# A change to a kernel

A Trainium2 kernel in raw Bass. Each change is traced through the code before it is run; then its result is given, and at the end why.

## The inputs

From the reference program:

~~~python
D_MODEL = 1024
BATCH = 1
SEQ = 512
DEPTH = 1
CHUNK = 64
Q_BLOCK = 64
ROPE_THETA = 500000.0
EPS = 1e-6
A_HEADS = 8
A_HEAD_DIM = 64
A_WIDTH = A_HEADS * A_HEAD_DIM
IDX_HEADS = 16
IDX_DIM = 64
TOPK_MAX = 256
B_HEADS = 4
B_HEAD_DIM = 128
B_WIDTH = B_HEADS * B_HEAD_DIM
CONV_WIDTH = 4
IN_SIZES = (
    A_WIDTH, A_WIDTH, A_WIDTH, A_WIDTH,
    IDX_HEADS * IDX_DIM, IDX_DIM, IDX_HEADS,
    B_WIDTH, B_WIDTH, B_WIDTH, B_WIDTH, B_WIDTH,
    B_HEADS, B_HEADS,
    D_MODEL, D_MODEL,
)
N_IN = sum(IN_SIZES)
kernel_name = 'hybrid_dsa_mlstm_gated_merge'
_drawn_inputs = setup_inputs
def setup_inputs(seed: int = 0) -> dict:
    key = jax.random.key(seed)
    ks = jax.random.split(key, 12)
    f32 = jnp.float32
    x = jax.random.normal(ks[0], (BATCH, SEQ, D_MODEL), f32)
    norm_g = 1.0 + 0.05 * jax.random.normal(ks[1], (DEPTH, D_MODEL), f32)
    w_in = jax.random.normal(ks[2], (DEPTH, D_MODEL, N_IN), f32) * D_MODEL ** -0.5
    conv_w = jax.random.normal(ks[3], (DEPTH, CONV_WIDTH, 2 * B_WIDTH), f32) * CONV_WIDTH ** -0.5
    conv_b = 0.02 * jax.random.normal(ks[4], (DEPTH, 2 * B_WIDTH), f32)
    b_igate = 0.1 * jax.random.normal(ks[5], (DEPTH, B_HEADS), f32)
    b_fgate = 3.0 + 3.0 * jax.random.uniform(ks[6], (DEPTH, B_HEADS), f32)
    head_norm_g = 1.0 + 0.05 * jax.random.normal(ks[7], (DEPTH, B_WIDTH), f32)
    w_branch_a = jax.random.normal(ks[8], (DEPTH, A_WIDTH, D_MODEL), f32) * A_WIDTH ** -0.5
    w_branch_b = jax.random.normal(ks[9], (DEPTH, B_WIDTH, D_MODEL), f32) * B_WIDTH ** -0.5
    w_out = jax.random.normal(ks[10], (DEPTH, D_MODEL, D_MODEL), f32) * D_MODEL ** -0.5
    final_norm_g = 1.0 + 0.05 * jax.random.normal(ks[11], (D_MODEL,), f32)
    return {'x': x, 'norm_g': norm_g, 'w_in': w_in, 'conv_w': conv_w, 'conv_b': conv_b,
            'b_igate': b_igate, 'b_fgate': b_fgate, 'head_norm_g': head_norm_g,
            'w_branch_a': w_branch_a, 'w_branch_b': w_branch_b, 'w_out': w_out,
            'final_norm_g': final_norm_g}
def setup_inputs(seed=0):
    import zlib
    import numpy as np
    out = dict(_drawn_inputs(seed))
    spreads = {}
    factors = {'conv_b': 8.0, 'b_igate': 8.0, 'head_norm_g': 3.752}
    for name, (base, spread) in spreads.items():
        noise = np.random.default_rng([zlib.crc32(name.encode()), seed]).standard_normal(out[name].shape)
        drawn = base * np.exp(spread * noise) if base else spread * noise
        out[name] = __import__('jax').numpy.asarray(drawn.astype(out[name].dtype))
    for name, factor in factors.items():
        out[name] = (out[name] * factor).astype(out[name].dtype)
    return out
~~~

## The kernel

This version passes the check below. Parts that the changes do not touch are left out, as marked.

~~~python
from contextlib import ExitStack
import concourse.bass as bass
from concourse import mybir
ALU = mybir.AluOpType
ACT = mybir.ActivationFunctionType
F32 = mybir.dt.float32
F32R = mybir.dt.float32r
I32 = mybir.dt.int32
P = 128
D_MODEL = 1024
SEQ = 512
CHUNK = 64
EPS = 1e-6
A_HEADS, A_DIM = 8, 64
IDX_HEADS, IDX_DIM = 16, 64
LINE = 256
B_HEADS, B_DIM = 4, 128
CONV_WIDTH = 4
TOPK = min(256, SEQ // 4)
ROPE_THETA = 500000.0
ROT = A_DIM // 4
ROWS = 64
HALF = ROT // 2
WIDTH = 512
TILES = SEQ // P
KT = D_MODEL // P
KW = WIDTH // P
SIZES = (("aq", 512), ("ak", 512), ("av", 512), ("az", 512), ("iq", 1024), ("ik", 64), ("iw", 16),
         ("bq", 512), ("bk", 512), ("bv", 512), ("bz", 512), ("bo", 512), ("bi", 4), ("bf", 4),
         ("ga", 1024), ("gb", 1024))
COL = {}
N_IN = 0
for _name, _size in SIZES:
    COL[_name] = N_IN
    N_IN += _size
SMALL_A = IDX_DIM + IDX_HEADS
SMALL = SMALL_A + 2 * B_HEADS
GROUPS = ("iq0", "iq1", "aq", "ak", "bq", "bk", "bv", "av", "bo", "bz", "az")
GROUP_COL = {"iq0": COL["iq"], "iq1": COL["iq"] + WIDTH, **{n: COL[n] for n in GROUPS[2:]}}
CHAN_GROUPS = ("bq", "bk")
TURNED = ("aq", "ak")
UNITS = [("small", 0)] + [(g, j) for g in GROUPS for j in ((3, 2, 1) if g in ("iq0", "iq1") else range(TILES))]
UNIT = {u: n for n, u in enumerate(UNITS)}
N_IQ = 6
STAGED = [u for u in UNITS if u[0] in ("iq0", "iq1")]
TURNS = [(g, b) for g in TURNED for b in range(KW)]
SLOT = 1024
N_SMALL_SLOTS = 1
GATE0 = N_SMALL_SLOTS + 4 * len(GROUPS)
OUT0 = GATE0 + 3 * KT
N_SLOTS = OUT0 + KT
POOL_ROUNDS = (0, 1)
LAG = 2
WARM = 13
DVE_SLOTS = (3, OUT0 + 2, OUT0 + 4, OUT0 + 6, OUT0 + 7)
RAW = 3
EARLY = 4
LAST_PLACE = OUT0 + KT - 2
LATE0 = OUT0 + KT - 3
SPLIT = 7
SHARED_SQUARE = 2
RELUS = 2
def group_slot(g):
    return N_SMALL_SLOTS + 4 * GROUPS.index(g)
SCORES = [(i, h) for i in (3, 2, 1) for h in range(IDX_HEADS)]
ATTN = [(i, h) for h in range(A_HEADS) for i in range(TILES)]
PAIR = 2 * TILES
Q_HI, Q_LO = 3, 4
def first_quarter(g):
    return 4 * [u[0] for u in UNITS].index(g)
def score_place(s):
    return first_quarter("iq1") + 4 + (4 * s) // 5
def attn_place(s):
    return first_quarter("bo") + 7 + s
SPLIT_AT = {attn_place(TILES * h - 6) if h > 1 else first_quarter("bo") + 2 * h: h for h in range(A_HEADS)}
def plan():
    at = {}
    def put(p, *job):
        at.setdefault(p, []).append(job)
    first = {g: first_quarter(g) for g in GROUPS}
    put(first["iq0"], "small_tok")
    put(first["iq0"] + 3, "ik_chan")
    put(first["iq0"] + 8, "gate_rows")
    put(first["iq1"] + 3, "gate_cols")
    for n, u in enumerate(STAGED):
        put(4 * UNIT[u] + 4 + 2, "stage_chan", n)
    for k in range(4):
        put(first["ak"] + k, "swap", k)
        put(first["ak"] + 30 + k, "swap", KW + k)
    for m, p in enumerate((6, 12, 18, 24, 40, 45, 50, 55)):
        put(first["ak"] + p, "turn", m)
    for b, p in enumerate((48, 51, 55, 59)):
        put(first["ak"] + p, "parts", b)
    for s in range(len(SCORES)):
        put(score_place(s), "score", s)
    for h in range(B_HEADS):
# ... lines 97 to 126 left out
SIDE, FIRST = plan()
OUT_UNITS = [(i, s, slice(s * WIDTH, (s + 1) * WIDTH)) for i in range(TILES) for s in range(2)][:-1] + \
    [(TILES - 1, 1, slice(WIDTH, WIDTH + WIDTH // 2)), (TILES - 1, 2, slice(WIDTH + WIDTH // 2, 2 * WIDTH))]
SHARE = 640
RING_OF = {"small_tok": "tr", "ik_chan": "tr", "gate_rows": "tr", "gate_cols": "tr", "stage_chan": "tr",
           "probs_chan": "tr", "sums_chan": "tr", "out_b_chan": "tr",
           "score": "q", "qk_b": "q", "qk_a": "q", "pv_b": "o", "pv_a": "o", "kt_b": "tr", "state_b": "o"}
NOT_PE = ("scales_in", "scales", "decay_b", "swap", "turn", "parts", "rec", "spread", "o_scale", "gate_hi", "gate_lo")
def fills():
    n = {"tr": 0, "q": 0, "o": 0}
    last = {}
    bank, before, order = {}, {}, {}
    for job in [job for p in sorted(SIDE) for job in SIDE[p] if job[0] not in NOT_PE]:
        order[job] = len(order)
        ring = RING_OF[job[0]]
        bank[job] = n[ring] % 2
        before[job] = last.get((ring, bank[job]))
        n[ring] += 1
        last[(ring, bank[job])] = job
    return bank, before, order
BANK, BEFORE, ORDER = fills()
LAST_TR = [max((job for job in ORDER if RING_OF[job[0]] == "tr" and BANK[job] == b), key=ORDER.get) for b in range(2)]
OUT_ORDER = [("out_b_chan", j) for j in range(TILES)]
ROUNDS = TOPK // 8
# ... lines 151 to 163 left out
TOPK_AT = round_plan()
NO_KEY = -3.0e38
TAKEN = -3.3e38
BETWEEN = -3.15e38
MASKED = -1.0e30
ROOT_SEED = 0x5F3759DF
def hybrid_kernel(nc, x, norm_g, w_in, conv_w, conv_b, b_igate, b_fgate, head_norm_g,
                  w_branch_a, w_branch_b, w_out, final_norm_g, ident_d, rope_d, out):
    ctx = ExitStack()
    with ctx:
        def sem(name):
            return ctx.enter_context(nc.semaphore(name))
        top = [(nc.sbuf_base + LINE - 1) // LINE * LINE]
        def zone(size):
            at = top[0]
            top[0] += size
            return at
        def at(name, shape, dt, offset):
            return nc.alloc_sbuf_tensor_at(name, shape, dt, offset=offset)
# ... lines 183 to 196 left out
        z_g2 = zone(8256)
        h_hi = at("h_hi", [P, KT, SEQ], F32R, z_hhi)
        h_lo = at("h_lo", [P, KT, SEQ], F32R, z_hlo)
        w_raw = at("w_raw", [P, RAW, SLOT], F32, z_raw)
        w_hi = at("w_hi", [P, SPLIT, SLOT], F32R, z_whi)
        w_lo = at("w_lo", [P, SPLIT, SLOT], F32R, z_wlo)
        o = [z_const]
        def const(name, shape, dt=F32):
            size = 4
            for n in shape[1:]:
                size *= n
            t = at(name, shape, dt, o[0])
            o[0] += (size + 31) // 32 * 32
            assert o[0] <= z_const + 3488
            return t
# ... lines 212 to 244 left out
        neg_m_d = nc.dram_tensor("neg_m_d", (B_HEADS, SEQ), F32).ap()
        rec_d = nc.dram_tensor("rec_d", (A_HEADS, SEQ), F32).ap()
# ... lines 247 to 262 left out
        x_tok = at("x_tok", [P, TILES, D_MODEL], F32, z_c)
        small_chan = at("small_chan", [SMALL, SEQ], F32, z_c)
        ik_twice = at("ik_twice", [P, TILES, P], F32, z_c + 4096)
        f_row = at("f_row", [B_HEADS, SEQ], F32, z_c + 6144)
# ... lines 267 to 284 left out
        conv_acc = at("conv_acc", [P, 2, SEQ], F32, z_h)
        probs = [at("probs0", [P, SEQ], F32, z_h), at("probs1", [P, SEQ], F32, z_f + 14336)]
        probs_t = at("probs_t", [P, (TILES + 2) * SEQ], F32, z_h + 2048)
        gated = at("gated", [P, 2, WIDTH], F32, z_e)
        assert z_b == z_a + 18432
        w_early = at("w_early", [P, SLOT], F32, z_e)
        w_late = [at(f"w_late{n}", [P, SLOT], F32, place)
                  for n, place in enumerate((z_a + 16384, z_a + 20480, z_h + 8192))]
        x_norm = at("x_norm", [P, TILES, D_MODEL], F32, z_f)
        iq_parts = at("iq_parts", [P, 2, IDX_HEADS // 2, 3 * P], F32R, z_f)
        assert z_g1 == z_f + 16384
        qk_b = at("qk_b", [P, 2 * B_HEADS, SEQ], F32, z_f)
        ob_hi = at("ob_hi", [P, KW, SEQ], F32R, z_a)
        ob_lo = at("ob_lo", [P, KW, SEQ], F32R, z_a + 8192)
        v_b = at("v_b", [P, TILES, B_HEADS, B_DIM + 1], F32, z_g1 + LINE - 64)
        o_at = at("o_at", [P, KW, SEQ], F32, z_g1)
        cell = at("cell", [P, TILES, B_HEADS, B_DIM + 1], F32, z_g2)
        sig = at("sig", [P, 2, 2, WIDTH], F32, z_g2)
        prod = at("prod", [P, 2, 2, WIDTH], F32, z_g1)
        x_again = at("x_again", [P, TILES, D_MODEL], F32, z_hhi)
        final_row = at("final_row", [P, D_MODEL], F32, z_a + 8192)
        w_last = [at("w_last_hi", [P, SLOT], F32R, z_f), at("w_last_lo", [P, SLOT], F32R, z_f + 4096)]
        y_tok = at("y_tok", [P, 2, D_MODEL], F32, z_hlo)
        y_norm = at("y_norm", [P, 2, D_MODEL], F32, z_hlo + 8192)
        square = at("square", [P, 2, WIDTH], F32, z_g1)
        pj = [ctx.enter_context(nc.psum_tensor(f"pj{b}", [P, WIDTH], F32)) for b in range(2)]
        tr = [ctx.enter_context(nc.psum_tensor(f"tr{b}", [P, WIDTH], F32)) for b in range(2)]
        qb = [ctx.enter_context(nc.psum_tensor(f"qb{b}", [P, WIDTH], F32)) for b in range(2)]
        ob = [ctx.enter_context(nc.psum_tensor(f"ob{b}", [P, WIDTH], F32)) for b in range(2)]
        start_banks = [pj[0], pj[1], tr[0], tr[1], qb[0], qb[1], ob[0], ob[1]]
        BANKS = {"tr": tr, "q": qb, "o": ob}
        x_in = [sem(f"x_in{j}") for j in range(TILES)]
        const_in = sem("const_in")
        late_in = sem("late_in")
        norm_row_in = sem("norm_row_in")
        final_row_in = sem("final_row_in")
        x_again_in = sem("x_again_in")
        raw_in = [sem(f"raw_in{r}") for r in range(RAW + N_SLOTS - LATE0 + 1)]
        hi_made = sem("hi_made")
        hi_by_pool = sem("hi_by_pool")
        lo_by_pool = sem("lo_by_pool")
        lo_by_dve = sem("lo_by_dve")
        slot_used = sem("slot_used")
        x_squared = sem("x_squared")
        x_root = sem("x_root")
        x_scaled = sem("x_scaled")
        x_rstd = sem("x_rstd")
        x_half_squared = sem("x_half_squared")
        x_half_scaled = sem("x_half_scaled")
        x_turned = sem("x_turned")
        h_hi_made = sem("h_hi_made")
        h_lo_made = sem("h_lo_made")
        unit_full = sem("unit_full")
        unit_out = sem("unit_out")
        side_done = sem("side_done")
        ik_ready = sem("ik_ready")
        ik_hi_made = sem("ik_hi_made")
        ik_lo_made = sem("ik_lo_made")
        v_ones_made = sem("v_ones_made")
        rows_read = sem("rows_read")
        gate_in = sem("gate_in")
        gate_ln = sem("gate_ln")
        gate_logs = sem("gate_logs")
        rows_ready = sem("rows_ready")
        neg_m_made = sem("neg_m_made")
        neg_m_kept = sem("neg_m_kept")
        neg_m_spread = sem("neg_m_spread")
        gate_tok_made = sem("gate_tok_made")
        en_made = sem("en_made")
        blank_made = sem("blank_made")
        rope_made = sem("rope_made")
        swap_in = sem("swap_in")
        sin_made = sem("sin_made")
        cos_made = sem("cos_made")
        turned = sem("turned")
        k_hi_made = sem("k_hi_made")
        k_lo_made = sem("k_lo_made")
        k_in_bank = sem("k_in_bank")
        rotated = sem("rotated")
        part_hi_made = sem("part_hi_made")
        part_lo_made = sem("part_lo_made")
        q_hi_made = sem("q_hi_made")
        q_lo_made = sem("q_lo_made")
# ... lines 368 to 419 left out
        stored = [sem(f"stored{b}") for b in range(2)]
        dve_step = sem("dve_step")
        act_step = sem("act_step")
        pool_step = sem("pool_step")
        block = ctx.enter_context(nc.Block())
        def slot_pos(n):
            if n < GATE0:
                return n % SPLIT
            if n < OUT0:
                return (GATE0 + 3 * ((n - GATE0) // 3 % 2) + (n - GATE0) % 3) % SPLIT
            if n == LAST_PLACE:
                return SPLIT
            return (n - OUT0 + GATE0 + 6 - (n > LAST_PLACE)) % SPLIT
        def split_slot(n):
            p = slot_pos(n)
            return (w_last[0][:, :], w_last[1][:, :]) if p == SPLIT else (w_hi[:, p, :], w_lo[:, p, :])
        def raw_place(n):
            if n == EARLY:
                return RAW + N_SLOTS - LATE0
            return n % RAW if n < LATE0 else RAW + n - LATE0
        def raw_before(n):
            for m in range(n - 1, -1, -1):
                if raw_place(m) == raw_place(n):
                    return m
            return None
        def raw_slot(n):
            if n == EARLY:
                return w_early[:, :]
            return w_raw[:, n % RAW, :] if n < LATE0 else w_late[n - LATE0][:, :]
        def slot_before(n):
            for m in range(n - 1, -1, -1):
                if slot_pos(m) == slot_pos(n):
                    return m
            return None
        def out_bank(m):
            ring = [pj[(len(UNITS) + s) % 2] for s in range(2)] + tr
            return ring[m % 4]
        def wait_lo(eng, n):
            if n in DVE_SLOTS:
                eng.wait_ge(lo_by_dve, DVE_SLOTS.index(n) + 1)
            else:
                eng.wait_ge(lo_by_pool, sum(1 for m in range(n + 1) if m not in DVE_SLOTS))
        def wait_hi(eng, n):
            if n in POOL_ROUNDS:
                eng.wait_ge(hi_by_pool, POOL_ROUNDS.index(n) + 1)
            else:
                eng.wait_ge(hi_made, sum(1 for m in range(n + 1) if m not in POOL_ROUNDS))
        def remainder(eng, n):
            wait_hi(eng, n)
            m = slot_size(n)
            hi, lo = split_slot(n)
            eng.tensor_tensor(lo[:, 0:m], raw_slot(n)[:, 0:m], hi[:, 0:m].bitcast(F32), ALU.subtract).then_inc(lo_by_dve if n in DVE_SLOTS else lo_by_pool, 1)
        def slot_size(n):
            return KT * SMALL if n == 0 else SLOT
        def bank_of(job):
            return BANKS[RING_OF[job[0]]][BANK[job]]
        def wait_full(eng, job):
            eng.wait_ge(side_done, ORDER[job] + 1)
        def wait_read(eng, job):
            kind = job[0]
            if kind == "small_tok":
                eng.wait_ge(ik_ready, 1)
            elif kind == "ik_chan":
                eng.wait_ge(ik_lo_made, 1)
            elif kind == "gate_rows":
                eng.wait_ge(rows_read, 2)
                eng.wait_ge(rope_made, 4)
            elif kind == "gate_cols":
                eng.wait_ge(gate_tok_made, 1)
            elif kind == "stage_chan":
                eng.wait_ge(part_lo_made, 2 * job[1] + 2)
            elif kind == "score":
                eng.wait_ge(relu_made, job[1] + 1)
            elif kind == "qk_b":
                eng.wait_ge(sp_made, job[1] + 1)
            elif kind == "kt_b":
                eng.wait_ge(k_tok_made, job[1] + 1)
            elif kind == "state_b":
                eng.wait_ge(state_made, job[1] + 1)
            elif kind == "pv_b":
                eng.wait_ge(cell_made, 2 * job[1] + job[2] + 1)
            elif kind == "qk_a":
                eng.wait_ge(z_made, job[1] + 1)
# ... lines 503 to 529 left out
        def wait_slot_used(eng, n):
            if n < N_SMALL_SLOTS:
                eng.wait_ge(unit_full, 1)
            elif n < GATE0:
# ... lines 534 to 536 left out
                else:
                    eng.wait_ge(unit_full, max(u for u, v in enumerate(UNITS) if v[0] == GROUPS[g]) + 1)
            elif n < OUT0:
                c, q = divmod(n - GATE0, 3)
# ... lines 541 to 544 left out
        def part(job, e):
            g, j = STAGED[job[1]]
            same, other = slice(e * A_DIM, (e + 1) * A_DIM), slice((1 - e) * A_DIM, (2 - e) * A_DIM)
            src = bank_of(job)[same, :].rearrange("p (b t) -> p b t", t=P)
            b0 = 0 if g == "iq0" else 4
            cols = slice((j - 1) * P, j * P)
            return src, iq_parts[same, e, b0:b0 + 4, cols], iq_parts[other, e, b0:b0 + 4, cols]
        def k_part(b, e):
            same, other = slice(e * A_DIM, (e + 1) * A_DIM), slice((1 - e) * A_DIM, (2 - e) * A_DIM)
            return tr[b % 2][same, :], k_chan[same, b, :], k_parts[same, e, b, :], k_parts[other, e, b, :]
        def turned_rows(g, b):
            return (q_a if g == "aq" else k_chan)[:, b, :]
        def turned_block(s):
            i, h = ATTN[s]
            if h % 2 == 0:
                return probs_t[:, 0:(i + 1) * SEQ].rearrange("p (j n) -> p j n", n=SEQ)[:, :, i * P:(i + 1) * P]
            first = (TILES - i) * SEQ
            return probs_t[:, first:first + (i + 1) * (SEQ + P)].rearrange("p (j n) -> p j n", n=SEQ + P)[:, :, 0:P]
        def turned_keys(e, j):
            first = j * (SEQ + P) if e == 0 else (TILES - j) * SEQ
            return probs_t[:, first:first + SEQ - j * P]
        def gated_bank(b):
            return pj[UNIT[("az", b)] % 2] if b < KW - 1 else bank_of(("pv_a", b))
        def unit_slots(u):
            g, j = UNITS[u]
            if g == "small":
                return []
            n = group_slot(g) + 4
            if g in ("iq0", "iq1"):
                return {3: [n, n + 1], 2: [n + 2], 1: [n + 3]}[j]
            if g == "az":
                return [n + j] if j < 3 else []
            return [n + j]
        def slots_quarter(u):
            if u == UNIT[("iq0", 3)]:
                return 0
            return 1 if u + 1 < len(UNITS) and UNITS[u + 1][0] != UNITS[u][0] else -1
        @block.sync
        def _(sp):
# ... lines 584 to 589 left out
            def load(n):
                r = raw_place(n)
                if n < LATE0 and raw_before(n) is not None:
                    wait_lo(sp, raw_before(n))
                raw = raw_slot(n)
                if n == 0:
                    small = raw[:, 0:KT * SMALL].rearrange("p (k n) -> p k n", n=SMALL)
                    sp.dma_start(small[:, :, 0:SMALL_A], w_in_k[:, :, COL["ik"]:COL["ik"] + SMALL_A])\
                        .then_inc(raw_in[r], 16)
                    sp.dma_start(small[:, :, SMALL_A:SMALL], w_in_k[:, :, COL["bi"]:COL["bi"] + 2 * B_HEADS])\
                        .then_inc(raw_in[r], 16)
                elif n < GATE0:
# ... lines 602 to 620 left out
                    sp.wait_ge(zt_made, 2 * TILES)
                    for late in range(LATE0, N_SLOTS):
                        load(late)
                load(n)
                if n == RAW - 1:
                    sp.dma_start(rope[:, :, :, :], rope_d.rearrange("(t p) a d -> p t a d", p=P)).then_inc(late_in, 16)
                    sp.dma_start(gate_bias[:, 0:B_HEADS], b_igate.partition_broadcast(P)).then_inc(late_in, 16)
                    sp.dma_start(gate_bias[:, B_HEADS:2 * B_HEADS], b_fgate.partition_broadcast(P)).then_inc(late_in, 16)
                    sp.dma_start(conv_b_col[:, :], conv_b).then_inc(late_in, 16)
                    sp.dma_start(conv_w_col[:, :, :], conv_w).then_inc(late_in, 16)
                if n == group_slot("ak"):
                    sp.wait_ge(neg_m_made, 1)
                    sp.dma_start(neg_m_d, neg_m[:, :]).then_inc(neg_m_kept, 16)
                if n == group_slot("ak") + 1:
                    sp.wait_ge(neg_m_kept, 16)
                    wait_full(sp, ("gate_cols",))
                    for h in range(B_HEADS):
                        sp.dma_start(neg_m_all[:, h, :], neg_m_d[h].partition_broadcast(P)).then_inc(neg_m_spread, 16)
                if n == group_slot("bo"):
                    wait_full(sp, ("gate_rows",))
                    sp.dma_start(norm_b_row[:, :], head_norm_g.partition_broadcast(P)).then_inc(norm_row_in, 16)
            wait_slot_used(sp, OUT0 - 2)
            sp.dma_start(x_again[:, :, :], x_t).then_inc(x_again_in, 16)
            sp.wait_ge(branch_full, 2 * KT)
            sp.dma_start(final_row[:, :], final_norm_g.partition_broadcast(P)).then_inc(final_row_in, 16)
            out_t = out.rearrange("(t p) d -> p t d", p=P)
            for i in range(TILES):
                sp.wait_ge(y_scaled, i + 1)
                sp.dma_start(out_t[:, i, 0:SHARE], y_norm[:, i % 2, 0:SHARE]).then_inc(stored[i % 2], 16)
            for b in range(2):
                sp.wait_ge(stored[b], 32 * TILES // 2)
        def raw_count(n):
            def dmas(m):
                return 2 if m == 0 or (GATE0 <= m < OUT0 and (m - GATE0) % 3 == 2) else 1
            return 16 * sum(dmas(m) for m in range(n + 1) if raw_place(m) == raw_place(n))
        @block.gpsimd
        def _(pool):
            steps = [2]
            lo_count = [0]
            def pool_remainder(n):
                lo_count[0] += 1
                remainder(pool, n)
            def step(ins):
                steps[0] += 1
                ins.then_inc(pool_step, 1)
                pool.wait_ge(pool_step, steps[0])
            pool.memset(one_col[:, :], 1.0)
            pool.memset(eps_col[:, 0:1], EPS)
            pool.memset(eps_col[:, 1:2], 4 * EPS).then_inc(eps_made, 1)
            pool.memset(mask0, 0.0).then_inc(pool_step, 1)
            pool.wait_ge(pool_step, 1)
            pool.memset(mask0[0:CHUNK, CHUNK:P], MASKED).then_inc(pool_step, 1)
            pool.memset(gate_l[:, :, :], 0.0)
            pool.memset(two_rows[:, :], 0.0)
            pool.memset(cos_t[:, :], 1.0)
            pool.memset(sin_t[:, :], 0.0)
            pool.memset(swapped[:, :, :], 0.0).then_inc(blank_made, 1)
            def side(p):
                if p == first_quarter("bo"):
                    wait_full(pool, ("pv_b", B_HEADS - 1, 1))
                    pool.wait_ge(lo_by_pool, sum(1 for m in range(group_slot("bz") + 1) if m not in DVE_SLOTS))
                    for e in range(2):
                        other = slice((1 - e) * A_DIM, (2 - e) * A_DIM)
                        pool.memset(q_lo[other, e::2, :].bitcast(F32), 0.0).then_inc(q_lo_zeroed, 1)
                        pool.wait_ge(q_lo_zeroed, e + 1)
                if p in SPLIT_AT:
                    h = SPLIT_AT[p]
                    same = slice(h % 2 * A_DIM, (h % 2 + 1) * A_DIM)
                    pool.wait_ge(q_hi_made, h + 1)
                    if h % 2:
                        pool.wait_ge(lo_by_pool, lo_count[0])
                        if p // 4 > UNIT[("bz", 0)]:
                            pool.wait_ge(gated_b_made, p // 4 - UNIT[("bz", 0)])
                    hi = q_twice[same, h % Q_HI, :]
                    pool.tensor_tensor(q_lo[same, h % Q_LO, :], q_a[same, h // 2, :], hi.bitcast(F32),
                                       ALU.subtract).then_inc(q_lo_made, 1)
                    pool.wait_ge(q_lo_made, h + 1)
                for job in SIDE.get(p, []):
                    if job[0] == "turn":
                        m = job[1]
                        g, b = TURNS[m]
                        pool.wait_ge(rope_made, 4)
                        pool.wait_ge(swap_in, 64 * (TURNED.index(g) + 1))
# ... lines 704 to 714 left out
            for n in range(N_SMALL_SLOTS + 4):
                if n in POOL_ROUNDS:
                    pool.wait_ge(raw_in[raw_place(n)], raw_count(n))
                    m = slot_size(n)
                    pool.tensor_copy(split_slot(n)[0][:, 0:m], raw_slot(n)[:, 0:m]).then_inc(hi_by_pool, 1)
                if n not in DVE_SLOTS:
                    pool_remainder(n)
            def inverse_root():
# ... lines 723 to 736 left out
            def gated_cell(j):
                ring = gated[:, j % 2, :].rearrange("p (h d) -> p h d", d=B_DIM)
                pool.wait_ge(zg_scaled, j + 1)
                pool.wait_ge(b_normed, j + 1)
                pool.tensor_tensor(ring, ring, cell[:, j, :, 0:B_DIM], ALU.mult).then_inc(gated_b_made, 1)
            for u, (g, j) in enumerate(UNITS):
                if UNITS[u - 1][0] == "bz":
                    gated_cell(UNITS[u - 1][1])
# ... lines 745 to 763 left out
            for c in range(KT):
                for n in range(GATE0 + 3 * (c + 1), GATE0 + 3 * (c + 2)):
                    if n not in DVE_SLOTS:
                        pool_remainder(n)
                if c == KT - 1:
                    for n in range(OUT0 + 3, N_SLOTS):
                        if n not in DVE_SLOTS:
                            pool_remainder(n)
                pool.wait_ge(m_hi_made, c + 1)
                pool.tensor_tensor(m_lo[:, c, :], prod[:, c % 2, 0, :], m_hi[:, c, :].bitcast(F32), ALU.subtract)\
                    .then_inc(m_lo_made, 1)
        @block.scalar
        def _(act):
            steps = [0]
            def link(ins):
                steps[0] += 1
                ins.then_inc(act_step, 1)
                act.wait_ge(act_step, steps[0])
# ... lines 782 to 801 left out
            def round_slot(n):
                act.wait_ge(raw_in[raw_place(n)], raw_count(n))
                if n == LAST_PLACE:
                    act.wait_ge(branch_full, 2 * KT - 1)
                elif slot_before(n) is not None:
                    wait_slot_used(act, slot_before(n))
                m = slot_size(n)
                act.activation(split_slot(n)[0][:, 0:m], raw_slot(n)[:, 0:m], ACT.Copy).then_inc(hi_made, 1)
            act.wait_ge(const_in, 32)
            for k in range(KT):
                act.wait_ge(x_turned, k + 1)
                act.activation(h_hi[:, k, :], start_banks[k][:, :], ACT.Copy, scale=norm_col[:, k:k + 1])\
                    .then_inc(h_hi_made, 1)
            round_slot(2)
            round_slot(3)
            def job_side(job):
# ... lines 818 to 844 left out
                elif kind == "parts":
# ... lines 846 to 855 left out
                    for e in range(2):
                        _, src, hi, _ = k_part(b, e)
                        act.activation(hi, src, ACT.Copy).then_inc(k_hi_made, 1)
                elif kind == "stage_chan":
                    wait_full(act, job)
                    for e in range(2):
                        src, hi, _ = part(job, e)
                        act.activation(hi, src, ACT.Copy).then_inc(part_hi_made, 1)
                elif kind == "score":
                    s = job[1]
# ... lines 866 to 949 left out
            def evacuate(u):
# ... lines 951 to 954 left out
                if g == "small":
                    act.activation(small_chan[:, :], src[0:SMALL, :], ACT.Copy).then_inc(done, 1)
                    round_slot(4)
                elif g in TURNED:
# ... lines 959 to 988 left out
            def split_queries(h):
                e = h % 2
                same, other = slice(e * A_DIM, (e + 1) * A_DIM), slice((1 - e) * A_DIM, (2 - e) * A_DIM)
                if h == 0:
                    wait_full(act, ("pv_b", B_HEADS - 1, 1))
                if h >= Q_HI:
                    wait_full(act, ("qk_a", TILES * (h - Q_HI + 1) - 1))
                act.wait_ge(turned, KW)
                act.activation(q_twice[same, h % Q_HI, :], q_a[same, h // 2, :], ACT.Copy).then_inc(q_hi_made, 1)
                act.activation(q_twice[other, h % Q_HI, :], q_a[same, h // 2, :], ACT.Copy).then_inc(q_doubled, 1)
            def normalise(j):
                if j == 0:
                    act.wait_ge(b_shift, 1)
                for h in range(B_HEADS):
                    c = cell[:, j, h, 0:B_DIM]
                    ins = act.activation(c, c, ACT.Identity, scale=b_rstd[:, j, h:h + 1], bias=b_mean_neg[:, j, h:h + 1])
                ins.then_inc(b_normed, 1)
            def silu_conv(b):
                act.wait_ge(conv_done, b + 1)
                act.activation(qk_b[:, b, :], conv_acc[:, b % 2, :], ACT.Silu).then_inc(qk_b_ready, 1)
            for u, (g, j) in enumerate(UNITS):
                if slots_quarter(u) < 0:
                    for n in unit_slots(u):
# ... lines 1012 to 1027 left out
            for c in range(KT):
# ... lines 1029 to 1046 left out
                act.activation(m_hi[:, c, :], prod[:, c % 2, 0, :], ACT.Copy).then_inc(m_hi_made, 1)
            for m, (i, piece, cols) in enumerate(OUT_UNITS):
                width = cols.stop - cols.start
                act.wait_ge(y_added, m + 1)
# ... lines 1051 to 1067 left out
        def _(dve):
            steps = [0]
            def link(ins):
                steps[0] += 1
                ins.then_inc(dve_step, 1)
                dve.wait_ge(dve_step, steps[0])
# ... lines 1074 to 1088 left out
            for k in range(KT):
                dve.wait_ge(h_hi_made, k + 1)
                dve.scalar_tensor_tensor(out=h_lo[:, k, :], in0=start_banks[k][:, :], scalar=norm_col[:, k:k + 1],
                                         in1=h_hi[:, k, :].bitcast(F32), op0=ALU.mult, op1=ALU.subtract)\
                    .then_inc(h_lo_made, 1)
            remainder(dve, 3)
            dve.wait_ge(late_in, 16 * 5)
            def rotate_from_bank(dst, src, cos, sin):
                heads = src.rearrange("p h (a d) -> p h a d", d=HALF)
                dve.tensor_tensor(heads[:, :, 2:4, :], heads[:, :, 1::-1, :],
                                  sin.rearrange("p h (a d) -> p h a d", d=HALF), ALU.mult)
                link(dve.tensor_tensor(dst[..., 0:ROT], src[..., 0:ROT], cos, ALU.mult))
                return dve.tensor_tensor(dst[..., 0:ROT], src[..., ROT:2 * ROT], dst[..., 0:ROT], ALU.add)
            def absolute(dst, src):
                return dve.scalar_tensor_tensor(out=dst, in0=src, scalar=-1.0, in1=src, op0=ALU.mult, op1=ALU.max)
            log_f = gate_l[:, :, 32:32 + B_HEADS]
            def small(job):
                wait_full(dve, job)
                v = bank_of(job)[:, 0:TILES * SMALL].rearrange("p (t n) -> p t n", n=SMALL)
                gates, keys = v[:, :, SMALL_A:SMALL], v[:, :, 0:IDX_DIM]
                link(dve.tensor_tensor(gates, gates, gate_bias[:, :].unsqueeze(1).to_broadcast([P, TILES, 2 * B_HEADS]),
                                       ALU.add))
# ... lines 1111 to 1127 left out
            def forget_log():
                dve.wait_ge(gate_ln, 1)
                dve.tensor_tensor(log_f, log_f, gate_t[:, :, :], ALU.subtract)\
                    .then_inc(gate_logs, 1)
            def rows(job):
# ... lines 1133 to 1136 left out
                dve.wait_ge(rows_read, 1)
                dve.tensor_tensor(a_row, bank_of(job)[0:B_HEADS, :], f_row[:, :], ALU.subtract)\
                    .then_inc(rows_read, 1)
                dve.wait_ge(rows_read, 2)
                link(dve.tensor_tensor_scan(max_row[:, :], a_row, a_row, 0.0, ALU.max, ALU.max))
                dve.tensor_scalar(neg_m[:, :], max_row[:, :], -1.0, None, ALU.mult).then_inc(neg_m_made, 1)
                dve.scalar_tensor_tensor(out=nm_row, in0=max_row[:, :], scalar=-1.0, in1=f_row[:, :],
                                         op0=ALU.mult, op1=ALU.subtract).then_inc(rows_ready, 1)
            def score_step(job):
                s = job[1]
# ... lines 1147 to 1161 left out
            def top_round(i, r):
                w = (i + 1) * P
                acc = score[:, i - 1, 0:w]
                link(dve.max(top8[:, i, :], acc))
                link(dve.match_replace(acc, top8[:, i, :], acc, TAKEN))
                if r == ROUNDS - 1:
                    link(dve.tensor_scalar(acc, acc, BETWEEN, MASKED, ALU.is_gt, ALU.mult))
            def conv(b):
                u = UNIT[("bq", 0)] + b
                dve.wait_ge(unit_out, u + 1)
                for t in range(CONV_WIDTH - 1):
                    late = CONV_WIDTH - 1 - t
                    acc = conv_acc[:, b % 2, late:SEQ]
                    ins = dve.scalar_tensor_tensor(
                        out=acc, in0=pj[u % 2][:, 0:SEQ - late],
                        scalar=conv_w_col[:, b, t:t + 1], in1=acc, op0=ALU.mult, op1=ALU.add)
                    if t < CONV_WIDTH - 2:
                        link(ins)
                ins.then_inc(conv_done, 1)
            def job_side(job):
# ... lines 1182 to 1190 left out
                elif kind == "ik_chan":
                    dve.wait_ge(ik_hi_made, 1)
                    dve.tensor_tensor(ik_lo[:, :], bank_of(job)[:, :], ik_hi[:, :].bitcast(F32), ALU.subtract)\
                        .then_inc(ik_lo_made, 1)
                elif kind == "parts":
                    b = job[1]
                    for e in range(2):
                        src, _, hi, lo = k_part(b, e)
                        dve.wait_ge(k_in_bank, b + 1)
                        dve.wait_ge(k_hi_made, 2 * b + e + 1)
                        dve.tensor_tensor(lo, src, hi.bitcast(F32), ALU.subtract).then_inc(k_lo_made, 1)
                elif kind == "stage_chan":
                    for e in range(2):
                        src, hi, lo = part(job, e)
                        dve.wait_ge(part_hi_made, 2 * job[1] + e + 1)
                        dve.tensor_tensor(lo, src, hi.bitcast(F32), ALU.subtract).then_inc(part_lo_made, 1)
                elif kind == "score":
                    score_step(job)
# ... lines 1209 to 1219 left out
                elif kind == "scales_in":
# ... lines 1221 to 1224 left out
                    dve.tensor_tensor(chunk_w[:, 0:n, :], gate_tok[:, 0, 0:n, :], ends[:, 0:n, :], ALU.add)
                    dve.tensor_tensor(chunk_w[:, n:2 * n - 1, :], ends[:, 1:n, :], ends[:, 0:n - 1, :], ALU.subtract)\
                        .then_inc(chunk_w_in, 1)
                elif kind == "state_b":
# ... lines 1229 to 1271 left out
                elif kind == "gate_lo":
                    b = job[1]
                    dve.wait_ge(oa_hi_made, b + 1)
                    dve.tensor_tensor(oa_lo[:, b, :], gated_bank(b)[:, :], oa_hi[:, b, :].bitcast(F32), ALU.subtract)\
                        .then_inc(oa_lo_made, 1)
                elif kind == "out_b_chan":
# ... lines 1278 to 1280 left out
                    dve.scalar_tensor_tensor(
                        out=ob_lo[:, :, j * P:(j + 1) * P], in0=src, scalar=0.5,
                        in1=ob_hi[:, :, j * P:(j + 1) * P].bitcast(F32), op0=ALU.mult, op1=ALU.subtract)\
                        .then_inc(o_lo, 1)
            def cell_scale():
                wait_read(dve, ("pv_b", B_HEADS - 1, 1))
                dve.wait_ge(en_made, 1)
                link(absolute(den[:, :, :], cell[:, :, :, B_DIM]))
                link(dve.tensor_tensor(den[:, :, :], den[:, :, :], en_m[:, :, :], ALU.max))
                link(dve.reciprocal(den[:, :, :], den[:, :, :]))
# ... lines 1291 to 1348 left out
            def unit_rest(u):
                g, j = UNITS[u]
                if g == "bo":
                    dve.wait_ge(bo_scaled, j + 1)
                    for h in range(B_HEADS):
                        ins = dve.bn_stats(bn6[:, h, :], cell[:, j, h, 0:B_DIM])
                    link(ins)
                    for h in range(B_HEADS):
                        ins = dve.bn_aggr(mean_var[:, j, h, :], bn6[:, h, :])
                    ins.then_inc(b_var_made, 1)
                    dve.wait_ge(b_var_made, j + 1)
# ... lines 1360 to 1370 left out
            for c in range(KT):
                if c == 0:
                    job_side(("gate_lo", KW - 1))
                if c == KT - 1:
                    for n in DVE_SLOTS[1:3]:
                        remainder(dve, n)
                for s in range(2):
                    n = 2 * c + s
                    u = len(UNITS) + n
                    if c == KT - 1 and s == 1:
                        remainder(dve, OUT0 + 6)
                    wait_unit_read(dve, u)
                    dve.wait_ge(branch_full, n + 1)
# ... lines 1384 to 1389 left out
                dve.tensor_tensor(prod[:, c % 2, 0, :], prod[:, c % 2, 0, :], prod[:, c % 2, 1, :], ALU.add)\
                    .then_inc(merged, 1)
            remainder(dve, OUT0 + 7)
            dve.wait_ge(x_again_in, 16)
            dve.wait_ge(final_row_in, 16)
            for m, (i, piece, cols) in enumerate(OUT_UNITS):
                width = cols.stop - cols.start
                if cols.stop == D_MODEL:
# ... lines 1398 to 1420 left out
        def _(pe):
            def three(bank, a, b, first, last):
                (a_hi, a_lo), (b_hi, b_lo) = a, b
                pe.matmul(bank, a_hi, b_hi, start=first, stop=False)
                pe.matmul(bank, a_hi, b_lo, start=False, stop=False)
                return pe.matmul(bank, a_lo, b_hi, start=False, stop=last)
            def w_part(n, a, b):
                hi, lo = split_slot(n)
                return hi[:, a:b], lo[:, a:b]
            def h_part(k, a, b):
                return h_hi[:, k, a:b], h_lo[:, k, a:b]
            pe.wait_ge(pool_step, 2)
            for _ in range(WARM):
# ... lines 1434 to 1443 left out
            def side(job):
# ... lines 1445 to 1447 left out
                bank = bank_of(job)
                if BEFORE[job] is not None:
                    wait_read(pe, BEFORE[job])
                if kind == "small_tok":
                    wait_unit_read(pe, 0)
                    for j in range(TILES):
                        ins = pe.transpose(bank[:, j * SMALL:(j + 1) * SMALL], small_chan[:, j * P:(j + 1) * P],
                                           ident[0:SMALL, 0:SMALL])
                elif kind == "ik_chan":
                    pe.wait_ge(ik_ready, 1)
# ... lines 1458 to 1473 left out
                elif kind == "score":
# ... lines 1475 to 1481 left out
                    queries = iq_parts[:, h % 2, h // 2, (i - 1) * P:i * P]
                    pe.matmul(bank[:, 0:w], queries, ik_hi[:, 0:w], start=True, stop=False)
                    ins = pe.matmul(bank[:, 0:w], queries, ik_lo[:, 0:w], start=False, stop=True)
                elif kind == "kt_b":
                    h = job[1]
# ... lines 1487 to 1506 left out
                elif kind == "pv_b":
# ... lines 1508 to 1511 left out
                    for c in (2 * g, 2 * g + 1):
# ... lines 1513 to 1515 left out
                        if c:
                            ins = pe.matmul(bank[:, cols], q_e[:, h % 2, (c - 1) * P:c * P], state[:, h % 2, c - 1, :],
                                            start=False, stop=True)
                elif kind == "qk_a":
                    s = job[1]
# ... lines 1521 to 1524 left out
                        pe.wait_ge(q_lo_zeroed, 2)
                    if i == 0:
                        pe.wait_ge(q_doubled, h + 1)
                        pe.wait_ge(q_lo_made, h + 1)
                    e, b, t = h % 2, h // 2, slice(i * P, (i + 1) * P)
                    pe.matmul(bank[:, 0:w], q_twice[:, h % Q_HI, t], k_parts[:, e, b, 0:w], start=True, stop=False)
                    ins = pe.matmul(bank[:, 0:w], q_lo[:, h % Q_LO, t], k_parts[:, e, b, 0:w], start=False, stop=True)
                elif kind == "probs_chan":
                    s = job[1]
                    pe.wait_ge(probs_made, s + 1)
                    i, h = ATTN[s]
                    for j in range(i + 1):
                        n = j if h % 2 == 0 else i - j
                        ins = pe.transpose(bank[:, n * P:(n + 1) * P], probs[s % 2][:, j * P:(j + 1) * P], ident[:, :])
                elif kind == "pv_a":
                    b = job[1]
                    wait_read(pe, ("probs_chan", PAIR * b + PAIR - 1))
                    for j in range(TILES):
                        for e in range(2):
                            same = slice(e * A_DIM, (e + 1) * A_DIM)
                            head = 2 * b + e
                            ins = pe.matmul(bank[same, j * P:SEQ], v_a[:, j, head * A_DIM:(head + 1) * A_DIM],
                                            turned_keys(e, j), start=(j == 0), stop=(j == TILES - 1),
                                            tile_position=(0, e * A_DIM))
                elif kind == "sums_chan":
                    b = job[1]
                    pe.wait_ge(rec_made, b + 1)
                    ins = pe.transpose(bank[0:PAIR, 0:P], p_rec[:, PAIR * b:PAIR * (b + 1)], ident[:, :])
                elif kind == "out_b_chan":
                    pe.wait_ge(gated_b_made, job[1] + 1)
                    ring = gated[:, OUT_ORDER.index(job) % 2, :]
                    for b in range(KW):
                        ins = pe.transpose(bank[:, b * P:(b + 1) * P], ring[:, b * P:(b + 1) * P], ident[:, :])
                ins.then_inc(side_done, 1)
            for u, (g, j) in enumerate(UNITS):
                bank = pj[u % 2]
                if u >= 2:
                    wait_unit_read(pe, u - 2)
                if g == "small":
                    out = bank[0:SMALL, :]
                    wait_hi(pe, 0)
                    for k in range(KT):
                        hi = w_part(0, k * SMALL, (k + 1) * SMALL)[0]
                        pe.wait_ge(h_hi_made, k + 1)
                        if k == 0:
                            pe.wait_ge(h_lo_made, 1)
                        pe.matmul(out, hi, h_hi[:, k, :], start=(k == 0), stop=False)
                        if k == LAG:
                            wait_lo(pe, 0)
                        for m in range(k if k > LAG else 0, k + 1 if k >= LAG else 0):
                            lo = w_part(0, m * SMALL, (m + 1) * SMALL)[1]
                            pe.matmul(out, lo, h_hi[:, m, :], start=False, stop=False)
                        pe.wait_ge(h_lo_made, k + 1)
                        ins = pe.matmul(out, hi, h_lo[:, k, :], start=False, stop=(k == KT - 1))
                    ins.then_inc(unit_full, 1)
                    continue
                units = [v for v in UNITS if v[0] == g]
                if u == 1:
                    t = slice(j * P, (j + 1) * P)
                    def by_remainders(q):
                        n = group_slot(g) + q
                        wait_lo(pe, n)
                        for k in (2 * q, 2 * q + 1):
                            c = (k % 2) * WIDTH
                            ins = pe.matmul(bank[:, :], h_hi[:, k, t], w_part(n, c, c + WIDTH)[1], start=False, stop=(k == KT - 1))
                        return ins
                    for q in range(4):
                        n = group_slot(g) + q
                        wait_hi(pe, n)
                        for k in (2 * q, 2 * q + 1):
                            c = (k % 2) * WIDTH
                            hi = w_part(n, c, c + WIDTH)[0]
                            pe.matmul(bank[:, :], h_hi[:, k, t], hi, start=(k == 0), stop=False)
                            pe.matmul(bank[:, :], h_lo[:, k, t], hi, start=False, stop=False)
                        if q:
                            by_remainders(q - 1)
                        if q == 3:
                            by_remainders(q).then_inc(unit_full, 1)
                        for job in SIDE.get(4 * u + q, []):
                            side(job)
                    continue
                for q in range(4):
                    n = group_slot(g) + q
                    if (g, j) == units[0]:
                        wait_lo(pe, n)
                    for k in (2 * q, 2 * q + 1):
                        c = (k % 2) * WIDTH
                        if g in CHAN_GROUPS + TURNED + ("az",):
                            a, b = w_part(n, c + j * P, c + (j + 1) * P), h_part(k, 0, SEQ)
                        else:
                            a, b = h_part(k, j * P, (j + 1) * P), w_part(n, c, c + WIDTH)
                        ins = three(bank[:, :], a, b, k == 0, k == KT - 1)
                    if q == 3:
                        ins.then_inc(unit_full, 1)
                    elif (g, j) == units[-1]:
# ... lines 1620 to 1622 left out
            for c in range(KT):
                for s in range(2):
# ... lines 1625 to 1628 left out
                    for k in range(KT):
                        ins = three(pj[u % 2][:, :], w_part(n, k * P, (k + 1) * P), h_part(k, 0, SEQ), k == 0, k == KT - 1)
                    ins.then_inc(unit_full, 1)
                n = GATE0 + 3 * c + 2
                wait_lo(pe, n)
                if c == 0:
                    pe.wait_ge(o_lo, TILES)
                    pe.wait_ge(oa_lo_made, KW)
                for s, (hi, lo) in enumerate(((ob_hi, ob_lo), (oa_hi, oa_lo))[::-1]):
                    if c >= 2:
                        pe.wait_ge(sig_used, 2 * (c - 2) + s + 1)
                    bank = (qb if s == 0 else ob)[c % 2]
                    for k in range(KW):
                        ins = three(bank[:, :], w_part(n, (s * KW + k) * P, (s * KW + k + 1) * P),
                                    (hi[:, k, :], lo[:, k, :]), k == 0, k == KW - 1)
                    ins.then_inc(branch_full, 1)
            def out_part(m, ks):
# ... lines 1646 to 1654 left out
                for k in ks:
                    if m == 0:
                        pe.wait_ge(m_lo_made, k + 1)
                        wait_lo(pe, OUT0 + k)
                    ins = three(bank, (m_hi[:, k, t], m_lo[:, k, t]), w_part(OUT0 + k, cols.start, cols.stop),
                                k == 0, k == KT - 1)
                if KT - 1 in ks:
# ... lines 1662 to 1668 left out
_INS = ["x", "norm_g", "w_in", "conv_w", "conv_b", "b_igate", "b_fgate", "head_norm_g",
        "w_branch_a", "w_branch_b", "w_out", "final_norm_g"]
def _rope_table():
    import numpy as np
    inv = np.float32(ROPE_THETA) ** (-(np.arange(HALF, dtype=np.float32) * np.float32(2.0) / np.float32(ROT)))
    ang = np.arange(SEQ, dtype=np.float32)[:, None] * inv.astype(np.float32)[None, :]
    cos, sin = np.cos(ang), np.sin(ang)
    return np.stack([np.concatenate([cos, cos], 1), np.concatenate([-sin, sin], 1)], 1).astype(np.float32)
def kernel(**inputs):
    import numpy as np
    import concourse.bacc as bacc
    from concourse.bass_utils import run_bass_kernel_spmd
    nc = bacc.Bacc("TRN2", target_bir_lowering=False, num_devices=1)
    arrays, args = {}, []
    def give(name, a):
        arrays[name] = a
        args.append(nc.dram_tensor(name, a.shape, mybir.dt.from_np(a.dtype), kind="ExternalInput").ap())
# ... lines 1686 to 1696 left out
    args.append(nc.dram_tensor("out_0", (SEQ, D_MODEL), F32, kind="ExternalOutput").ap())
# ... lines 1698 to 1701 left out
~~~

## The check

Each version is built for the chip and then run in the instruction-level simulator with its race detector on. The run must end, and the outputs must be finite and agree with the reference within bounds. A version can fail by a data race, a semaphore race, a deadlock, NaN or inf, wrong values, a read of memory that it has not written, or a refusal by the build. The simulator fills memory that was never written with NaN and refuses most reads of bytes that still belong to an earlier tile.

## Change 1, to the kernel above

~~~diff
--- before.py
+++ after.py
@@ -52,6 +52,10 @@
 POOL_ROUNDS = (0, 1)
 LAG = 2
 WARM = 13
+SMALL_ORDER = [("hh", 0), ("hh", 1), ("hl", 0), ("hh", 2), ("hl", 1), ("lh", 0), ("hh", 3), ("lh", 1), ("hl", 2), ("lh", 2)]
+for _k in range(4, KT):
+    SMALL_ORDER += [("hh", _k), ("lh", _k - 1), ("hl", _k - 1)]
+SMALL_ORDER[-1:] = [("lh", KT - 1), ("hl", KT - 2), ("hl", KT - 1)]
 DVE_SLOTS = (3, OUT0 + 2, OUT0 + 4, OUT0 + 6, OUT0 + 7)
 RAW = 3
 EARLY = 4
@@ -1563,19 +1567,15 @@
                 if g == "small":
                     out = bank[0:SMALL, :]
                     wait_hi(pe, 0)
-                    for k in range(KT):
-                        hi = w_part(0, k * SMALL, (k + 1) * SMALL)[0]
+                    for n, (kind, k) in enumerate(SMALL_ORDER):
+                        hi, lo = w_part(0, k * SMALL, (k + 1) * SMALL)
+                        if (kind, k) == ("lh", 0):
+                            wait_lo(pe, 0)
                         pe.wait_ge(h_hi_made, k + 1)
-                        if k == 0:
-                            pe.wait_ge(h_lo_made, 1)
-                        pe.matmul(out, hi, h_hi[:, k, :], start=(k == 0), stop=False)
-                        if k == LAG:
-                            wait_lo(pe, 0)
-                        for m in range(k if k > LAG else 0, k + 1 if k >= LAG else 0):
-                            lo = w_part(0, m * SMALL, (m + 1) * SMALL)[1]
-                            pe.matmul(out, lo, h_hi[:, m, :], start=False, stop=False)
-                        pe.wait_ge(h_lo_made, k + 1)
-                        ins = pe.matmul(out, hi, h_lo[:, k, :], start=False, stop=(k == KT - 1))
+                        if kind == "hl":
+                            pe.wait_ge(h_lo_made, k + 1)
+                        ins = pe.matmul(out, lo if kind == "lh" else hi, h_lo[:, k, :] if kind == "hl" else h_hi[:, k, :],
+                                        start=(n == 0), stop=(n == 3 * KT - 1))
                     ins.then_inc(unit_full, 1)
                     continue
                 units = [v for v in UNITS if v[0] == g]
~~~

### Trace

1. The diff, in order.
   - Hunk 1 adds the module list `SMALL_ORDER`, built from `KT`. It touches no memory.
   - Hunk 2 replaces the loop of unit `("small", 0)` on the tensor queue. The matmuls write `out = bank[0:SMALL, :]` with `bank = pj[u % 2]`. They read `h_hi`, `h_lo` and slot 0 of `w_hi`/`w_lo`, wait on `h_hi_made`, `h_lo_made` and the slot-0 semaphores, and end with `unit_full`. The block `if k == 0: pe.wait_ge(h_lo_made, 1)` is removed.

2. Is the list complete? The literal has 10 entries: hh0, hh1, hl0, hh2, hl1, lh0, hh3, lh1, hl2, lh2. The loop adds three entries for each of k = 4..7: (hh4, lh3, hl3), (hh5, lh4, hl4), (hh6, lh5, hl5), (hh7, lh6, hl6), which gives 22. `SMALL_ORDER[-1:] = [...]` then replaces hl6 by lh7, hl6, hl7, which gives 24. Each of hh, lh and hl covers 0..7 exactly once. `stop=(n == 3 * KT - 1)` is n = 23, the last entry hl7. `KT` is defined above the new lines. The sum of products is complete, so no term is lost or doubled.

3. Accumulation flags. `start=(n == 0)` falls on hh0, the first matmul of this unit's group; the other 23 accumulate over the same SMALL = 64 + 16 + 8 = 88 partitions and 512 columns. The Trainium skill's PSUM page asks for the first matmul of a group to carry the clearing flag, and it does. All operands are float32r slices already used by the old loop, and `lo if kind == "lh" else hi` pairs with `h_lo` only for "hl". Shapes are `[128, 88]` by `[128, 512]`, as before. No new operand kind appears.

4. Are the weight remainders written before use? `lo` is first an operand at lh0, entry 5, and `if (kind, k) == ("lh", 0): wait_lo(pe, 0)` stands before it. Slot 0 is not in `DVE_SLOTS`, so the wait is `lo_by_pool` at least 1, which `remainder` reaches after writing `lo[:, 0:m]` with m = 8 * 88 = 704, the full range. The later lh entries follow on the same queue. `wait_hi(pe, 0)` stays at the top and needs `hi_by_pool` at least 1. Both weight operands are covered.

5. Are the h operands covered? Each entry waits `h_hi_made` at least k + 1, and the "hl" entries also wait `h_lo_made` at least k + 1. Entry 0 (hh0): h_hi_made 1. Entry 2 (hl0): h_lo_made 1. A middle entry, 15 (hl4): h_lo_made 5. Entry 23 (hl7): h_lo_made 8. ScalarE and VectorE produce these in ascending k, one increment per k, so each wait guards the k that it names. Reads of SBUF here are ordered.

6. Could the waits lock up? The producers need `x_turned` and `h_hi_made`, which printed lines tie to work ahead of this loop; the slot-0 work needs its DMA and GpSimd. No printed producer of these values waits on `unit_full` from this unit. The new order removes waits or moves them later, so it adds no cycle.

7. What did the removed wait at k = 0 protect? The old first matmul ran only after `h_lo_made` reached 1, although it reads only `h_hi`. The operand cannot be the reason, so the destination is the question. For u = 0, `bank = pj[0]`. The table `start_banks = [pj[0], pj[1], tr[0], ...]` makes `start_banks[0]` that same bank. ScalarE reads it in `act.activation(h_hi[:, k, :], start_banks[k][:, :], ...)` for k = 0 and then increments `h_hi_made`. VectorE reads it in `dve.scalar_tensor_tensor(out=h_lo[:, k, :], in0=start_banks[k][:, :], ...)` for k = 0, after `dve.wait_ge(h_hi_made, k + 1)`, and then increments `h_lo_made`.

8. Under the new order, hh0 waits for `hi_by_pool` at least 1 and `h_hi_made` at least 1. VectorE's read of `pj[0]` for k = 0 waits for that same `h_hi_made` value. Both are released by one increment, and neither waits for the other. hh0 writes partitions 0..87, columns 0..511 of the bank; VectorE reads all 128 partitions and 512 columns. The overlap is 88 partitions. hh1, entry 1, also writes the bank before any `h_lo_made` wait. Only entry 2, hl0, waits `h_lo_made` at least 1, and by then two matmuls have been issued.

9. Does another line order them? The GpSimd copy behind `hi_by_pool` waits `raw_in` for slot 0; its own remainder and the constants do not depend on `h_lo_made`. hh1 waits `h_hi_made` at least 2, which is a ScalarE increment behind `x_turned` 2, not a VectorE one. Lines 1434 to 1443 of the tensor program are left out. They precede this loop, and the printed old code set its own `h_lo_made` wait after them; nothing printed shows an earlier one. A late slot-0 weight could delay hh0 in time, but a delay is not an ordering.

10. What follows on the machine? The skill's PSUM page says that TensorE writing and VectorE reading one bank and quadrant at once is a collision, even apart from the bytes; here the bytes overlap too. If hh0 came first, `h_lo[:, 0, :]` would be built from partial products instead of transposed x. The unordered pair itself exists on every schedule.

11. The remaining banks. The next unit writes `pj[1]`, which is `start_banks[1]`; it follows hl7 on the queue, whose wait is `h_lo_made` 8, so VectorE has read all eight start banks. The side jobs in `tr` also come later on that queue. `unit_full` is still incremented once, on the last matmul. The rebound names `n`, `kind`, `hi`, `lo` are assigned again before later printed use.

12. Weighing. The order list, flags, operands and remaining semaphores hold. The removed `pe.wait_ge(h_lo_made, 1)` was the ordering of VectorE's read of `pj[0]` before the first matmul overwrites it, and no printed line replaces it. The forecast is a data race on `pj[0]` between hh0 and the k = 0 remainder on VectorE, ahead of any wrong value that it might cause.

Verdict before the run: it fails with a data race (chance of passing: 4 in 100).

### Result

The version failed with a data race.

~~~text
PsumBankConflict: PSUM bank conflict (core 0): PE WRITE(pj0) and the earlier DVE READ(pj0) both use PSUM bank 0, partitions 0-31, and nothing orders them: the earlier instruction is DVE instruction #11 and engine PE is only synchronized with DVE instructions through #10.
Prior Instruction I-1648 : DVE TensorScalarPtr wait:S[h_hi_made]>=1 out=[dt.float32r@h_lo_50_set:[[4096, 128], [1, 512]]] in=[dt.float32@pj0_set:[[512, 128], [1, 512]], dt.float32@norm_col_57_set:[[8, 128], [1, 1]], dt.float32@h_hi_49_set:[[4096, 128], [1, 512]]] op0=AluOpType.mult reverse0=False op1=AluOpType.subtract reverse1=False apply_transpose=False is_tensor_scalar_addr=False is_scalar_tensor_tensor=True is_tensor_tensor_scan=False negate_second_output=False  update:S[h_lo_made]++1
Current Instruction I-2781 :  PE Matmult wait:S[h_hi_made]>=1 out=[dt.float32@pj0_set:[[512, 88], [1, 512]]] in=[dt.float32r@h_hi_49_set:[[4096, 128], [1, 512]], dt.float32r@w_hi_52_set:[[7168, 128], [1, 88]]] start_tensor_calc=True stop_tensor_calc=False tile_size=(128, 128) tile_position=(0, 0) 
~~~

## Trying a fix

Steps 7 and 8 found this. The message's PE WRITE(pj0) is hh0, I-2781, waiting only h_hi_made; DVE instruction #11, I-1648, is the k = 0 remainder reading pj0. The new loop must restore h_lo_made at least 1 before hh0, its first write.

~~~diff
--- before.py
+++ after.py
@@ -1573,5 +1573,5 @@
                             wait_lo(pe, 0)
                         pe.wait_ge(h_hi_made, k + 1)
-                        if kind == "hl":
+                        if kind == "hl" or n == 0:
                             pe.wait_ge(h_lo_made, k + 1)
                         ins = pe.matmul(out, lo if kind == "lh" else hi, h_lo[:, k, :] if kind == "hl" else h_hi[:, k, :],
~~~

Entry 0 is hh0 with k = 0, so the added condition waits for h_lo_made at least 1, after VectorE's read of pj0. Every later matmul follows on the tensor queue. That remainder needs only h_hi_made at least 1 and earlier work, as in the old loop, so no cycle arises. The new summation order keeps all 24 terms; only a hidden ordering or rounding difference remains as risk, and it is small. Chance of passing: 95 in 100.

The patched version passed the check.

The pass confirms that `or n == 0` orders VectorE's read of `pj[0]` before hh0, and that the new order of 24 matmuls meets the check's bounds; the patched version was not run on a chip. The fault is cured, and the rest of the reordering is kept. Given up is any overlap of hh0 and hh1 with VectorE's k = 0 remainder. The printed code shows no second place to mend.

## Why change 1 failed

The rule that decides the case is that two engines on one PSUM bank and quadrant must be ordered. It comes from the message and from the Trainium skill's PSUM page. Before the change, `if k == 0: pe.wait_ge(h_lo_made, 1)` gave that order. A chip is exposed too: the page gives `PSUM_COLLISION` and wrong read data when the two accesses meet. Whether they meet in time on a chip is not run.

The trace in hindsight. The forecast was right, and steps 7 and 8 decided it. Recounted: 10 + 12 - 1 + 3 = 24 entries, 88 partitions, 704 remainder columns; all hold. Step 6 errs in one clause: the new order does not only remove waits or move them later, since each "hh" wait on `h_hi_made` for k = 1 to 7 comes earlier in the queue (hh1's wait for 2 now stands before hl0). It also says that printed lines tie `x_turned` to work ahead of this loop, but no printed line raises `x_turned`. Its conclusion stands, because no printed producer of these values waits on `unit_full` from this unit, and the patched version ran to its end. Step 9 rested partly on lines 1434 to 1443, left out; the message settles that doubt, since PE had seen DVE only through #10. Step 10's account of spoiled `h_lo` values is not run.

To carry over. When a reordering of matmuls drops or moves a wait, whether or not it also guards an operand, check which other engine may still read or write the same quadrants of the destination PSUM bank, possibly under another name (here `start_banks[0]` for `pj[0]`), and whether a remaining wait orders the two.
